# A change to a kernel

A Trainium2 kernel in raw Bass. Each change is traced through the code before it is run; then its result is given, and at the end why.

## The inputs

From the reference program:

~~~python
D_MODEL = 1024
BATCH = 1
SEQ = 512
DEPTH = 2
CONV_WIDTH = 3
A_WIDTH = D_MODEL // 2
A_HEADS = 8
B_WIDTH = D_MODEL // 2
POOL_WINDOWS = (2, 4, 8, 16)
N_POOL_GROUPS = len(POOL_WINDOWS)
POOL_GROUP = B_WIDTH // N_POOL_GROUPS
EVEN_IN = 3 * A_WIDTH + B_WIDTH
HEAD_DIM = 64
N_HEADS = D_MODEL // HEAD_DIM
DILATED_PAIRS = ((128, 1), (512, 4), (2048, 16))
N_REL_BUCKETS = 32
REL_MAX_DISTANCE = 2048
D_FF = 2816
EPS = 1e-6
MASK_VALUE = -1e30
N_EVEN = (DEPTH + 1) // 2
N_ODD = DEPTH // 2
kernel_name = "hybrid_conv_pool_dilated_attn_trunk"
_drawn_inputs = setup_inputs
def setup_inputs(seed: int = 0) -> dict:
    key = jax.random.key(seed)
    ks = jax.random.split(key, 20)
    f32 = jnp.float32
    def nrm(k, shape, scale):
        return jax.random.normal(k, shape, f32) * scale
    return {
        "x": nrm(ks[0], (BATCH, SEQ, D_MODEL), 1.0),
        "rel_bias": nrm(ks[1], (N_REL_BUCKETS, N_HEADS), 0.5),
        "even_norm": 1.0 + nrm(ks[2], (N_EVEN, D_MODEL), 0.02),
        "even_w_in": nrm(ks[3], (N_EVEN, D_MODEL, EVEN_IN), D_MODEL ** -0.5),
        "even_conv_w": nrm(ks[4], (N_EVEN, CONV_WIDTH, A_WIDTH), CONV_WIDTH ** -0.5),
        "even_pool_w": nrm(ks[5], (N_EVEN, N_POOL_GROUPS, POOL_GROUP, POOL_GROUP), POOL_GROUP ** -0.5),
        "even_pool_scale": 1.0 + nrm(ks[6], (N_EVEN, B_WIDTH), 0.02),
        "even_w_out": nrm(ks[7], (N_EVEN, D_MODEL, D_MODEL), D_MODEL ** -0.5),
        "odd_norm": 1.0 + nrm(ks[8], (N_ODD, D_MODEL), 0.02),
        "odd_w_qkv": nrm(ks[9], (N_ODD, D_MODEL, 3 * D_MODEL), D_MODEL ** -0.5),
        "odd_q_norm": 1.0 + nrm(ks[10], (N_ODD, HEAD_DIM), 0.02),
        "odd_k_norm": 1.0 + nrm(ks[11], (N_ODD, HEAD_DIM), 0.02),
        "odd_w_o": nrm(ks[12], (N_ODD, D_MODEL, D_MODEL), D_MODEL ** -0.5),
        "ffn_norm": 1.0 + nrm(ks[13], (DEPTH, D_MODEL), 0.02),
        "ffn_w_up": nrm(ks[14], (DEPTH, D_MODEL, 2 * D_FF), D_MODEL ** -0.5),
        "ffn_conv_w": nrm(ks[15], (DEPTH, CONV_WIDTH, 2 * D_FF), CONV_WIDTH ** -0.5),
        "ffn_conv_b": nrm(ks[16], (DEPTH, 2 * D_FF), 0.02),
        "ffn_w_down": nrm(ks[17], (DEPTH, D_FF, D_MODEL), D_FF ** -0.5),
    }
def setup_inputs(seed=0):
    import zlib
    import numpy as np
    out = dict(_drawn_inputs(seed))
    spreads = {}
    factors = {'even_pool_scale': 5.192,
     'odd_norm': 8.0,
     'odd_q_norm': 8.0,
     'odd_k_norm': 8.0,
     'ffn_norm': 3.309,
     'ffn_conv_b': 3.44}
    for name, (base, spread) in spreads.items():
        noise = np.random.default_rng([zlib.crc32(name.encode()), seed]).standard_normal(out[name].shape)
        drawn = base * np.exp(spread * noise) if base else spread * noise
        out[name] = __import__('jax').numpy.asarray(drawn.astype(out[name].dtype))
    for name, factor in factors.items():
        out[name] = (out[name] * factor).astype(out[name].dtype)
    return out
~~~

## The kernel

This version passes the check below. Parts that the changes do not touch are left out, as marked.

~~~python
from contextlib import ExitStack
import math
import numpy as np
import concourse.bass as bass
from concourse import mybir
F32 = mybir.dt.float32
F32R = mybir.dt.float32r
I32 = mybir.dt.int32
ALU = mybir.AluOpType
ACT = mybir.ActivationFunctionType
P = 128
SEQ = 512
D = 1024
KT = D // P
TB = SEQ // P
D_FF = 2816
FT = D_FF // P
# ... lines 18 to 31 left out
RING = 4
SLOT = KT * P
DOWN_SPLIT = (6, 6, 5, 5)
assert sum(DOWN_SPLIT) == FT
FULL = (SLOT,) * RING
DOWN = tuple(n * P for n in DOWN_SPLIT)
QKV = (6 * P,) * RING
# ... lines 39 to 50 stand in the diff
PAIRED = KT // 2 - 1
FORMS = (("upper", "lower", "a", "b", "acd", "ac", "cd", "abcd", "d"),) * 2 + (
    ("upper", "a", "b", "acd", "ac", "cd", "lower1", "lower2", "abcd", "d"),) + (
    ("upper", "lower", "a", "b", "acd", "ac", "cd", "abcd", "d"),) * 2 + (
    ("upper", "a", "b", "acd", "ac", "cd", "abcd", "d", "lower"),)
# ... lines 56 to 61 stand in the diff
C_QK = C_GAIN + 4 * KT
C_CONVA = C_QK + 2
C_PSCALE = C_CONVA + TAPS * GROUPS
C_FFN = C_PSCALE + GROUPS
C_ONE = C_FFN + 2 * FT * 8
C_HEAD = C_ONE + 1
C_INV = C_HEAD + 2
C_IDENT = C_INV + GROUPS * PAD
NPAR = C_IDENT + P
MIX = 0
# ... lines 72 to 108 left out
class Steps:
    def __init__(self, eng, sem):
        self.eng, self.sem, self.n = eng, sem, 0
    def link(self, instruction):
        self.n += 1
        instruction.then_inc(self.sem, 1)
        self.eng.wait_ge(self.sem, self.n)
def trunk(nc, xt, params, onehot, count, rel, poolw, w_in, w_out, w_up, w_down, w_qkv, w_o, out):
    bias_rows = nc.dram_tensor("bias_rows", [2 * PAIRS, NVEC], F32, kind="Internal").ap()
    with ExitStack() as ctx:
        def sb(name, shape, dt=F32):
            return ctx.enter_context(nc.sbuf_tensor(name, shape, dt))
        def sem(name):
            return ctx.enter_context(nc.semaphore(name))
        x = sb("x", [P, KT, SEQ])
        x_parts = sb("x_parts", [P, 2, KT, SEQ], F32R)
        xh, xl = x_parts[:, 0, :, :], x_parts[:, 1, :, :]
        with nc.sbuf_tensor("sums_place", [P, 2, FT, SEQ], F32) as sums_place:
            pass
        both_parts = sb("both_parts", [P, 2, FT, SEQ], F32R)
        bh, bl = both_parts[:, 0, :, :], both_parts[:, 1, :, :]
        raw = [sb(f"raw{s}", [P, SLOT]) for s in range(RING)]
        wh = [sb(f"wh{s}", [P, SLOT], F32R) for s in range(RING)]
        wl = [sb(f"wl{s}", [P, SLOT], F32R) for s in range(RING)]
# ... lines 133 to 135 left out
        rstd = sb("rstd", [P, SEQ])
        ones = sb("ones", [P, P], F32R)
        acc_sq = sb("acc_sq", [P, 2 * SEQ])
        acc, sq = acc_sq[:, 0:SEQ], acc_sq[:, SEQ:2 * SEQ]
# ... lines 140 to 143 left out
        with nc.sbuf_tensor("work", [P, 6200], F32) as work:
            pass
        t_rest = sb("t_rest", [P, 6200], F32R)
        def tiles(sizes):
            at, views = 0, []
            for n in sizes:
                views.append(work[:, at:at + n])
                at += n
            assert at <= 6200
            return views
        front = [SEQ, SEQ + 2, SEQ, SEQ, SEQ + PAD, SEQ + PAD, SEQ, SEQ, GROUPS * P]
        hs, zc, cv, ya, pin, pa, pooled, cs, poolraw, pb = tiles(front + [SEQ + PAD])
        zg0, zu0, zg1, zu1, ug, uu0, uu1, sg, hf = tiles([SEQ + 2] * 4 + [SEQ] * 5)
# ... lines 157 to 162 stand in the diff
        bv_sb = sb("bv_sb", [P, NVEC])
        rel_t = sb("rel_t", [P, BUCKETS])
        sq_first = [sq[:], pooled, cs, pin[:, PAD:]]
        nmax = sb("nmax", [P, TB])
        gate = sb("gate", [P, 1])
        spare = sb("spare", [P, 1])
        den = sb("den", [P, TB])
        rden = sb("rden", [P, TB])
        bank = [ctx.enter_context(nc.psum_tensor(f"bank{b}", [P, SEQ], F32)) for b in range(4)]
        spt = ctx.enter_context(nc.psum_tensor("spt", [P, 3 * SEQ], F32))
        obank = ctx.enter_context(nc.psum_tensor("obank", [P, SEQ], F32))
        rbank = [spt[:, 0:SEQ], spt[:, SEQ:2 * SEQ]]
        nbank = spt[:, 2 * SEQ:3 * SEQ]
        qbank, kbank = bank[2], bank[3]
        first_acc = rbank[1]
# ... lines 178 to 188 left out
        s_raw = [sem(f"s_raw{s}") for s in range(RING)]
# ... lines 190 to 193 left out
        s_hi = sem("s_hi")
        s_lo = sem("s_lo")
        s_unit = sem("s_unit")
# ... lines 197 to 223 left out
        s_z = sem("s_z")
# ... lines 225 to 261 left out
        s_traw = sem("s_traw")
        s_thi = sem("s_thi")
        s_tlo = sem("s_tlo")
        s_value = sem("s_value")
        s_copied = sem("s_copied")
        s_v = sem("s_v")
        s_kept_sum = sem("s_kept_sum")
# ... lines 269 to 274 stand in the diff
        s_upper = sem("s_upper")
        sides = [slice(0, SEQ // 2), slice(SEQ // 2, SEQ)]
        def col(c):
            return par[:, bass.ds(c, 1)] if not isinstance(c, int) else par[:, c:c + 1]
        def tile(buf, k):
            if isinstance(k, int):
                return buf[:, k, :]
            return buf[:, bass.ds(k, 1), :].rearrange("p a t -> p (a t)")
        def plain(ap):
            return ap.bitcast(F32)
        ident = par[:, C_IDENT:C_IDENT + P]
        def chunk(buf, kk):
            return buf[:].rearrange("p (j k n) -> p j k n", j=4, k=2)[:, :, kk, :]
        def half(h):
# ... lines 289 to 309 left out
        def token_done(eng, pair, t):
            if t < TB - 1:
                eng.wait_ge(s_tok, pair * (TB - 1) + t + 1)
            else:
                eng.wait_ge(s_unit, U_QKV + pair * 4 + 4)
# ... lines 315 to 326 left out
        def t_part(group, form, lo):
            buf, at = t_place(form, group[0])
# ... lines 329 to 347 left out
        def form_unit(pair, name):
            first = first_of(form_layer(pair))
# ... lines 350 to 369 left out
        chain_bank, corner_bank, right_bank, lower_bank = bank[0], bank[2], nbank, obank
        plain_bank = rbank
        side_bank = [bank[1], bank[3]]
        t4_bank, n1_bank, n2_bank = bank[3][:], nbank, obank[:]
        def form_source(pair, name):
            if name == "cd":
                return cd_sum
            piece = {"acd": "a", "ac": "c", "abcd": "b", "lower1": "lower", "lower2": "lower"}.get(name, name)
            k0 = 4 if name == "lower2" else 0
            k1 = {"upper": 8, "lower": 8, "lower1": 4, "lower2": 8}.get(name, HALVED)
            return raw[raw_place[pair, piece][0]][:, k0 * P:k1 * P].rearrange("p (k n) -> p k n", n=P)
        def form_place(pair, name, buf):
            u = form_unit(pair, name)
            return buf[u % RING][:, 0:form_source(pair, name).shape[1] * P].rearrange("p (k n) -> p k n", n=P)
# ... lines 384 to 390 stand in the diff
                if not first:
                    sp.wait_ge(s_lo, u - RING + 1)
                sp.dma_start(dst, src).then_inc(s_raw[s], 16)
            def pick(w, i):
                return w[bass.ds(i, 1)].rearrange("a p n -> (a p) n")
            def x_load(k):
                sp.dma_start(x[:, k, :], xt[:, k, :]).then_inc(s_xin[k], 16)
            def first_rows(k0, k1):
                return w_in[0:4, :, k0 * P:k1 * P].rearrange("j p n -> p j n")
            def half_load(u, kk, done):
                sp.dma_start(chunk(raw[u], kk), first_rows(2 * u + kk, 2 * u + kk + 1)).then_inc(done, 16)
            def pair_load(u):
                dst = raw[u][:].rearrange("p (j n) -> p j n", j=4)
                sp.dma_start(dst, first_rows(2 * u, 2 * u + 2)).then_inc(s_raw[u], 16)
# ... lines 405 to 415 left out
            sp.dma_start(par[:, C_FFN:], params[:, C_FFN:]).then_inc(s_par_b, 16)
            sp.dma_start(poolraw, poolw).then_inc(s_pool, 16)
            for u in range(2):
                sp.wait_ge(s_lo_a[u], 1)
            with sp.Fori(1, GROUPS) as i:
                for s in range(RING):
                    load(U_IN + i * 4 + s, s, raw[s][:], pick(w_in, i * 4 + s))
            def residual_loads(base, w):
                with sp.Fori(0, KT // RING) as i:
# ... lines 425 to 431 stand in the diff
                    at = 0
                    for s, n in enumerate(DOWN_SPLIT):
                        load(down + i * 4 + s, s, raw[s][:, 0:n * P],
                             pick(w_down[:, :, at * P:(at + n) * P], i + layer * KT))
                        at += n
            def piece_load(pair, name):
                n = upper_tile(pair) + (name in ("c", "d", "lower"))
                k0, k1 = {"a": (0, HALVED), "b": (HALVED, 2 * HALVED), "c": (0, HALVED), "d": (HALVED, 2 * HALVED),
                          "upper": (2 * HALVED, FT), "lower": (2 * HALVED, FT)}[name]
                s, _ = raw_place[pair, name]
                sp.dma_start(raw[s][:, 0:(k1 - k0) * P],
                             w_down[KT * form_layer(pair) + n][:, k0 * P:k1 * P]).then_inc(s_piece[s], 16)
            def store(n):
                sp.wait_ge(s_x, 3 * KT + n + 1)
                sp.dma_start(out[n], x[:, n, :]).then_inc(s_store, 16)
            def rest_made(pair, name):
                sp.wait_ge(s_lo, form_unit(pair, name) + 1)
            def form_loads(layer, down):
                last = last_of(layer)
                for s, name in enumerate(("upper", "lower", "a", "b")):
                    sp.wait_ge(s_lo, down + RING + s + 1)
                    piece_load(first_of(layer), name)
                for pair in range(first_of(layer), last + 1):
# ... lines 455 to 462 left out
                    if pair < last:
                        rest_made(pair, "ac")
                        piece_load(pair + 1, "upper")
                        sp.wait_ge(s_v, sum_ready(pair, "abcd"))
# ... lines 467 to 471 left out
                    elif layer == 0:
                        sp.wait_ge(s_v, sum_ready(pair, "abcd"))
# ... lines 474 to 479 left out
            sp.dma_start(bv_sb[0:2 * PAIRS, :], count).then_inc(s_setup, 16)
# ... lines 481 to 493 left out
            for n, side in enumerate(sides):
                sp.wait_ge(s_last[n], 1)
                sp.dma_start(out[KT - 1][:, side], x[:, KT - 1, side]).then_inc(s_store, 16)
            sp.wait_ge(s_store, 16 * (KT + 1))
        @block.gpsimd
        def _(pool):
            def rest(u, s, n=SLOT):
                pool.wait_ge(s_hi, u + 1)
                nc.gpsimd.tensor_tensor(wl[s][:, 0:n], raw[s][:, 0:n], plain(wh[s][:, 0:n]),
                                        ALU.subtract).then_inc(s_lo, 1)
# ... lines 504 to 510 left out
            pool.wait_ge(s_hi, 1)
            rest_first(0, 1).then_inc(s_lo, 1)
# ... lines 513 to 532 left out
        def _(act):
# ... lines 534 to 538 left out
            def ahead(base, i, j, sizes=FULL):
                s = (j + 3) % RING
                round_unit(base // RING + i + (j + 3) // RING, s, n=sizes[s],
                           missing=FORM_ROUNDS if base >= U_QKV else 0)
# ... lines 543 to 552 left out
            def round_x(norm, k):
                act.wait_ge(s_x, k + ((norm - 1) * KT + 1))
                nc.scalar.activation(tile(xh, k), tile(x, k), ACT.Copy,
                                     scale=col(k + (C_GAIN + norm * KT))).then_inc(s_xh, 1)
# ... lines 557 to 560 left out
            def keep_rstd(spreads):
                act.wait_ge(s_bc, spreads)
                nc.scalar.activation(rstd[:], nbank, ACT.Copy).then_inc(s_rstd, 1)
# ... lines 564 to 571 left out
            act.wait_ge(s_raw[0], 16)
            round_chunk(0, 1).then_inc(s_hi, 1)
# ... lines 574 to 579 left out
            act.wait_ge(s_raw[1], 16)
            round_chunk(1, 1).then_inc(s_hi, 1)
# ... lines 582 to 595 left out
            nc.scalar.activation(ones[:], spread(col(C_ONE), [[0, P]]), ACT.Copy).then_inc(s_ones, 1)
            act.wait_ge(s_pool, 16)
            nc.scalar.activation(bh[:, POOLW, :], poolraw, ACT.Copy).then_inc(s_pwh, 1)
            for g in range(GROUPS):
# ... lines 600 to 607 left out
                nc.scalar.activation(cv, zc[:, 2:], ACT.Copy,
                                     scale=col(C_CONVA + TAPS * g + 2)).then_inc(s_cv, 1)
# ... lines 610 to 614 left out
                nc.scalar.activation(bh[:, MIX + g, :], ya, ACT.Copy).then_inc(s_yah, 1)
# ... lines 616 to 620 left out
                nc.scalar.activation(bh[:, POOLED + g, :], pooled, ACT.Copy).then_inc(s_pdh, 1)
            for g in range(GROUPS):
                act.wait_ge(s_yb, g + 1)
                nc.scalar.activation(bh[:, MIX + GROUPS + g, :], in_bank[(4 * GROUPS - 4 + g) % len(in_bank)], ACT.Copy,
                                     scale=col(C_PSCALE + g)).then_inc(s_ybh, 1)
            def residual(norm, base):
                steps = range(KT) if norm == 1 else (None, 3, 4, None, None, 5, 6, 7)
                for n, m in enumerate(steps):
                    if m is not None:
                        ahead(base, m // RING, m % RING)
                    if n:
                        prep(norm, n - 1)
                prep(norm, KT - 1)
# ... lines 634 to 665 stand in the diff
                act.wait_ge(s_h, (layer + 1) * FT)
                nc.scalar.activation(bh[:, FT - 1, :], hf, ACT.Copy).then_inc(s_hh, 1)
                paired_down(layer, down)
            def round_form(pair, name):
                if name in SUMS:
                    act.wait_ge(s_v, sum_ready(pair, name))
                else:
                    s, landed = raw_place[pair, "lower" if name in ("lower1", "lower2") else name]
                    act.wait_ge(s_piece[s], landed)
                act.wait_ge(s_unit, form_unit(pair, name) - RING + 1)
                nc.scalar.activation(form_place(pair, name, wh), form_source(pair, name),
                                     ACT.Copy).then_inc(s_hi, 1)
            def low_copies(g):
                group = T_GROUPS[g % len(T_GROUPS)]
                for n, (lower, right, b) in enumerate(((0, 1, n2_bank), (1, 1, t4_bank), (0, 0, n1_bank),
# ... lines 681 to 685 left out
                    nc.scalar.activation(t_sums(b, group), plain(h_part(group, lower, right, 1)),
                                         ACT.Copy).then_inc(s_copied, 1)
            def round_t(g):
                group = T_GROUPS[g % len(T_GROUPS)]
                for form, made, b in ((T3, 1, rstd), (N1, 3, n1_bank), (N2, 4, n2_bank), (T4, 4, t4_bank)):
                    act.wait_ge(s_traw, 4 * g + made)
                    nc.scalar.activation(t_part(group, form, 0).bitcast(F32R), t_sums(b, group),
                                         ACT.Copy).then_inc(s_thi, 1)
            def keep_sum(pair, name, dst):
                act.wait_ge(s_unit, form_unit(pair, name) + 1)
                nc.scalar.activation(dst, in_halves(chain_bank), ACT.Copy).then_inc(s_kept_sum, 1)
# ... lines 697 to 709 left out
            def paired_down(layer, down):
                first, last, t = first_of(layer), last_of(layer), layer * len(T_GROUPS)
# ... lines 712 to 786 left out
            def round_weights(pair, s):
                first = U_QKV + pair * RING
# ... lines 789 to 925 left out
        def _(dve):
            steps = Steps(dve, s_small)
            link = steps.link
# ... lines 929 to 1013 left out
            def bias_vectors():
# ... lines 1015 to 1017 left out
                nc.vector.tensor_tensor(near, near, rel_t[heads, 0:BUCKETS // 2], ALU.add).then_inc(s_bv, 1)
                for bucket, at, end in RUNS:
                    far = bv_sb[heads, P - 1 + at:P - 1 + end]
                    nc.vector.tensor_scalar(far, far, rel_t[heads, bucket:bucket + 1], None, ALU.add).then_inc(s_bv, 1)
            def rest_pool_weights():
                dve.wait_ge(s_pwh, 1)
                nc.vector.tensor_tensor(bl[:, POOLW, :], poolraw, plain(bh[:, POOLW, :]),
                                        ALU.subtract).then_inc(s_pwl, 1)
            dve.wait_ge(s_rstd, 1)
            for g in range(GROUPS):
                def scaled(dst, j):
                    if g == 0 and j < 3:
                        dve.wait_ge(s_first, j + 1)
                    else:
                        dve.wait_ge(s_unit, U_IN + 4 * g + j + 1)
# ... lines 1033 to 1036 left out
                nc.vector.tensor_tensor(zc[:, 2:], hs, cs, ALU.mult).then_inc(s_zc, 1)
# ... lines 1038 to 1043 left out
                nc.vector.tensor_tensor(ya, cs, cv, ALU.mult).then_inc(s_ya, 1)
                dve.wait_ge(s_yah, g + 1)
                nc.vector.tensor_tensor(bl[:, MIX + g, :], ya, plain(bh[:, MIX + g, :]),
                                        ALU.subtract).then_inc(s_yal, 1)
# ... lines 1048 to 1059 left out
                nc.vector.tensor_tensor(pooled[:, 0:PAD], small[:, 0, :], pin[:, PAD:2 * PAD],
                                        ALU.subtract).then_inc(s_pd, 1)
                dve.wait_ge(s_pdh, g + 1)
                nc.vector.tensor_tensor(bl[:, POOLED + g, :], pooled, plain(bh[:, POOLED + g, :]),
                                        ALU.subtract).then_inc(s_pdl, 1)
                if g == 0:
                    rest_pool_weights()
            for g in range(GROUPS):
                dve.wait_ge(s_ybh, g + 1)
                nc.vector.scalar_tensor_tensor(bl[:, MIX + GROUPS + g, :], in_bank[(4 * GROUPS - 4 + g) % len(in_bank)], col(C_PSCALE + g),
                                               plain(bh[:, MIX + GROUPS + g, :]),
                                               ALU.mult, ALU.subtract).then_inc(s_ybl, 1)
            def add_residual(n, used, block_bank, done=s_unit):
                dve.wait_ge(done, used)
                nc.vector.tensor_tensor(tile(x, n), block_bank, tile(x, n), ALU.add).then_inc(s_x, 1)
# ... lines 1075 to 1083 left out
                        add_residual(n, base + n + 1, (wo_bank if phase == 2 else out_bank)[n])
                    if n:
                        prep(phase + 1, n - 1)
                prep(phase + 1, KT - 1)
                rest_of_squares(phase + 1)
                wide_rsqrt(phase + 1)
            def ffn(layer, up, down):
# ... lines 1091 to 1106 stand in the diff
                                u, z[:, tap:tap + SEQ], col(i * 16 + (c + 4 * n + tap)), u,
# ... lines 1108 to 1113 stand in the diff
                    if not isinstance(f, int) or f > 1:
                        dve.wait_ge(s_hl, f - 1)
                    nc.vector.tensor_tensor(hf, sg, uu[j], ALU.mult).then_inc(s_h, 1)
                def rest(f, k):
                    dve.wait_ge(s_hh, f)
# ... lines 1119 to 1125 stand in the diff
                rest((layer + 1) * FT, FT - 1)
                paired_down(layer, down)
            def t_forms(g):
                group = T_GROUPS[g % len(T_GROUPS)]
                def value(n, dst, lower, right, low):
                    dve.wait_ge(s_copied, 4 * g + n + 1)
                    nc.vector.tensor_tensor(dst, plain(h_part(group, lower, right, 0)), low,
                                            ALU.add).then_inc(s_value, 1)
                h12, h21 = t_sums(acc, group), t_sums(sq, group)
                h22 = t4 = t_sums(t4_bank, group)
                h11 = n1 = t_sums(n1_bank, group)
                n2, t3 = t_sums(n2_bank, group), t_sums(rstd, group)
                value(0, h12, 0, 1, n2)
                value(1, h22, 1, 1, h22)
                dve.wait_ge(s_value, 4 * g + 2)
                nc.vector.tensor_tensor(t3, h22, h12, ALU.subtract).then_inc(s_traw, 1)
# ... lines 1142 to 1144 left out
                nc.vector.scalar_tensor_tensor(n2, t3, -1.0, h11, ALU.mult, ALU.subtract).then_inc(s_traw, 1)
                nc.vector.tensor_tensor(n1, h11, h12, ALU.subtract).then_inc(s_traw, 1)
# ... lines 1147 to 1149 left out
                nc.vector.scalar_tensor_tensor(t4, n2, -1.0, h21, ALU.mult, ALU.subtract).then_inc(s_traw, 1)
                for form, rounded, src in ((N1, 2, n1), (N2, 3, n2), (T3, 1, t3), (T4, 4, t4)):
                    dve.wait_ge(s_thi, 4 * g + rounded)
                    nc.vector.tensor_tensor(t_part(group, form, 1).bitcast(F32R), src, t_part(group, form, 0),
                                            ALU.subtract).then_inc(s_tlo, 1)
            def weight_sum(pair, name):
                def piece(which):
                    return form_source(pair, {"a": "a", "b": "b", "c": "ac", "d": "d"}[which])
                if name == "cd":
# ... lines 1159 to 1161 left out
                    if pair > first_of(form_layer(pair)):
                        dve.wait_ge(s_lo, form_unit(pair - 1, "cd") + 1)
                    dst, one, two = cd_sum, piece("c"), piece("d")
                elif name == "ac":
# ... lines 1166 to 1168 left out
                    dst, one, two = piece("c"), piece("a"), piece("c")
                elif name == "acd":
                    dve.wait_ge(s_lo, form_unit(pair, "a") + 1)
                    dve.wait_ge(s_v, sum_ready(pair, "ac"))
                    dst, one, two = piece("a"), cd_sum, piece("a")
                else:
                    dve.wait_ge(s_lo, form_unit(pair, "b") + 1)
                    dve.wait_ge(s_v, sum_ready(pair, "acd"))
                    dst, one, two = piece("b"), piece("a"), piece("b")
                nc.vector.tensor_tensor(dst, one, two, ALU.add).then_inc(s_v, 1)
# ... lines 1179 to 1182 left out
            def done(pair, name):
                dve.wait_ge(s_unit, form_unit(pair, name) + 1)
            def joined(dst, b, kept):
                return nc.vector.tensor_tensor(dst, in_halves(b), kept, ALU.add).then_inc(s_joined, 1)
            def halves(buf):
                return buf[:, 0, :], buf[:, 1, :]
            left, right = sides
            def rest_form(pair, name):
                u = form_unit(pair, name)
                dve.wait_ge(s_hi, u + 1)
                dve.wait_ge(s_lo, u)
                nc.vector.tensor_tensor(form_place(pair, name, wl), form_source(pair, name),
                                        plain(form_place(pair, name, wh)), ALU.subtract).then_inc(s_lo, 1)
            def upper_left(pair):
# ... lines 1197 to 1200 left out
                fold(upper_tile(pair), left, halves(kept_up), ALU.add).then_inc(s_upper, 1)
            def lower_right(pair):
# ... lines 1203 to 1207 left out
                fold(upper_tile(pair) + 1, right, halves(in_halves(corner_bank)), ALU.subtract).then_inc(s_corner, 1)
# ... lines 1209 to 1301 left out
            def paired_down(layer, down):
                first, last, t = first_of(layer), last_of(layer), layer * len(T_GROUPS)
# ... lines 1304 to 1459 left out
        def _(pe):
            mm = nc.tensor.matmul
# ... lines 1462 to 1466 left out
            def unit_ready(u):
                pe.wait_ge(s_lo, u + 1)
            def project(dst, u, s, buf_h=xh, buf_l=xl, at=0):
                unit_ready(u)
                for k in range(KT):
                    last = product(dst, s, k, buf_h[:, at + k, :], buf_l[:, at + k, :], k == 0, k == KT - 1)
                last.then_inc(s_unit, 1)
# ... lines 1474 to 1489 left out
            def first_two(norm, u, late=False):
                for k in range(KT):
# ... lines 1492 to 1494 left out
                    for n in range(2):
# ... lines 1496 to 1498 left out
                        if k == KT - 1:
                            last.then_inc(s_unit, 1)
# ... lines 1501 to 1507 left out
            for k in range(KT - 2):
                early = k < 4 and k % 2 == 0
# ... lines 1510 to 1512 left out
                else:
                    pe.wait_ge(s_hi, k // 2 + 1)
# ... lines 1515 to 1525 left out
                if k % 2:
                    last.then_inc(s_unit, 1)
            def first_end(j):
# ... lines 1529 to 1532 left out
                last.then_inc(s_first if j < 3 else s_unit, 1)
# ... lines 1534 to 1546 left out
            last.then_inc(s_unit, 1)
# ... lines 1548 to 1552 left out
            def out_tile(k):
                for n in range(2):
                    last = product(rbank[n], n, k, bh[:, MIX + k, :], bl[:, MIX + k, :], k == 0, k == KT - 1)
                    if k == KT - 1:
                        last.then_inc(s_unit, 1)
# ... lines 1558 to 1561 left out
            for g in range(GROUPS):
# ... lines 1563 to 1565 left out
                w = slice(g * P, (g + 1) * P)
                moving = (bh[:, POOLED + g, :], bl[:, POOLED + g, :])
                mm(pool_bank, bh[:, POOLW, w], moving[0], start=True, stop=False)
                mm(pool_bank, bh[:, POOLW, w], moving[1], start=False, stop=False)
                mm(pool_bank, bl[:, POOLW, w], moving[0], start=False, stop=True).then_inc(s_yb, 1)
            for g in range(GROUPS):
                pe.wait_ge(s_ybl, g + 1)
                out_tile(GROUPS + g)
            for n in range(2, KT):
                if n >= 4:
                    pe.wait_ge(s_x, n - 3)
                project(out_bank[n], U_OUT + n, n % RING, bh, bl, MIX)
            def up_part(j, k0, k1):
# ... lines 1579 to 1584 stand in the diff
                first_two(norm, up, late)
                if late:
                    unit_ready(up + 2)
                    wide_stats(norm)
                    up_part(2, 0, KT).then_inc(s_unit, 1)
# ... lines 1590 to 1596 stand in the diff
                def down_block(i, j, first=False):
                    k = 0
                    for s, count_ in enumerate(DOWN_SPLIT):
                        unit_ready(i * 8 + (down + 4 * j + s))
                        if first:
                            pe.wait_ge(s_hl, layer * FT + k + count_)
                        for at in range(count_):
                            last = product(rbank[j], s, at, bh[:, k, :], bl[:, k, :], k == 0, k == FT - 1)
                            k += 1
                        last.then_inc(s_unit, 1)
# ... lines 1607 to 1610 left out
            def halved(pair, name, b, parts, start):
# ... lines 1612 to 1615 left out
                for i in range(HALVED):
                    w = slice(i * P, (i + 1) * P)
                    moving = parts(i)
                    mm(wide, wh[s][:, w], moving, start=start and i == 0, stop=False,
                       skip_group_check=True)
                    last = mm(b[:, 0:SIDE], wl[s][:, w], moving[:, 0, :], start=False, stop=i == HALVED - 1,
                              skip_group_check=True)
                last.then_inc(s_unit, 1)
            def hidden_parts(lower, right):
                return lambda i: both_parts[:, :, i + HALVED * lower, right * SIDE:(right + 1) * SIDE]
            def t_parts(form):
                def parts(i):
                    buf, at = t_place(form, i)
                    return buf[:, at:at + SEQ].bitcast(F32R).rearrange(
                        "p (w n) -> p w n", w=2)
                return parts
            def plain_tiles(pair, name, b):
# ... lines 1633 to 1638 left out
                last.then_inc(s_unit, 1)
# ... lines 1640 to 1665 left out
                    plain_tiles(pair, "lower", plain_bank[1])
# ... lines 1667 to 1882 left out
            hi, lo = bh[:, MIX + KT - 1, :], bl[:, MIX + KT - 1, :]
# ... lines 1884 to 1920 left out
def kernel(x, rel_bias, even_norm, even_w_in, even_conv_w, even_pool_w, even_pool_scale, even_w_out,
# ... lines 1922 to 1928 left out
    up = np.stack([column_tiles(w) for w in a(ffn_w_up)])
# ... lines 1930 to 1951 left out
~~~

## The check

Each version is built for the chip and then run in the instruction-level simulator with its race detector on. The run must end, and the outputs must be finite and agree with the reference within bounds. A version can fail by a data race, a semaphore race, a deadlock, NaN or inf, wrong values, a read of memory that it has not written, or a refusal by the build. The simulator fills memory that was never written with NaN and refuses most reads of bytes that still belong to an earlier tile.

## Change 1, to the kernel above

~~~diff
--- before.py
+++ after.py
@@ -39,12 +39,12 @@
 U_IN = 0
 U_OUT = U_IN + 4 * GROUPS
 U_UP0 = U_OUT + KT
-U_DOWN0 = U_UP0 + 2 * FT
+U_DOWN0 = U_UP0 + 2 * FT + 2 * 4
 U_FORM0 = U_DOWN0 + 8
 U_QKV = U_FORM0 + 28
 U_WO = U_QKV + 4 * PAIRS
 U_UP1 = U_WO + KT
-U_DOWN1 = U_UP1 + 2 * FT
+U_DOWN1 = U_UP1 + 2 * FT + 2 * 4
 U_FORM1 = U_DOWN1 + 8
 assert all(u % RING == 0 for u in (U_OUT, U_UP0, U_DOWN0, U_FORM0, U_QKV, U_WO, U_UP1, U_DOWN1, U_FORM1))
 HALVED = 7
@@ -56,6 +56,14 @@
 FORM_ROUNDS = 7
 SIDED = 2
 SIDE = SEQ // 2
+UP_FORMED = (6, 7, 10, 11)
+UP_HALF = KT // 2
+UP_FREE = FT - 2 * UP_HALF
+UP_LOOP = 6
+def up_unit(layer, f):
+    return (U_UP0, U_UP1)[layer] + 2 * f + 2 * sum(g < f for g in UP_FORMED)
+def up_count(layer, f):
+    return layer * len(UP_FORMED) + UP_FORMED.index(f)
 T3, N2, N1, T4 = range(4)
 T_GROUPS = ((0, 1), (2, 3), (4, 5), (6,))
 C_GAIN = 0
@@ -157,6 +165,11 @@
         zg, zu, uu = [zg0, zg1], [zu0, zu1], [uu0, uu1]
         sc, t0, t1, qk0, qk1, qksq = tiles([SCORES] + [SEQ] * 2 + [TB * 2 * P] * 3)
         toep, qk = [t0, t1], [qk0, qk1]
+        up_used = 4 * (SEQ + 2) + 5 * SEQ
+        x_forms = work[:, up_used:up_used + 4 * SIDE]
+        x_gained = [work[:, up_used + 4 * SIDE:up_used + 4 * SIDE + SEQ], acc]
+        form_kept = [[work[:, up_used + (3 * n + m) * SIDE:up_used + (3 * n + m + 1) * SIDE] for m in range(3)]
+                     for n in range(2)]
         left_over = sq[:]
         guess_all = tiles([4 * (SEQ + 2), SEQ, SEQ])[2]
         acc_h, acc_l = bh[:, FT - 1, :], bl[:, FT - 1, :]
@@ -269,6 +282,15 @@
         s_joined = sem("s_joined")
         s_plain = sem("s_plain")
         s_corner = sem("s_corner")
+        s_wsum = sem("s_wsum")
+        s_cd = sem("s_cd")
+        s_xval = sem("s_xval")
+        s_xform = sem("s_xform")
+        s_xform_h = sem("s_xform_h")
+        s_xform_l = sem("s_xform_l")
+        s_form = sem("s_form")
+        s_form_kept = sem("s_form_kept")
+        s_form_add = sem("s_form_add")
         s_whole = sem("s_whole")
         s_side = [sem("s_side_left"), sem("s_side_right")]
         s_piece = [sem(f"s_piece{s}") for s in range(RING)]
@@ -384,7 +406,15 @@
         SUMS = {"cd": 1, "ac": 2, "acd": 3, "abcd": 4}
         def sum_ready(pair, name):
             return 4 * (pair - 1) + SUMS[name]
+        up_banks = ([rbank[0][:, 0:SIDE], rbank[1][:, 0:SIDE], nbank[:, 0:SIDE], obank[:, 0:SIDE]],
+                    [b[:, 0:SIDE] for b in bank])
+        def x_form(k, n, lo):
+            return (bh, bl)[lo][:, UP_FREE + 2 * k + n // 2, n % 2 * SIDE:(n % 2 + 1) * SIDE]
+        def x_form_place(k, buf):
+            return buf[:, UP_FREE + 2 * k:UP_FREE + 2 * k + 2, :].rearrange("p a t -> p (a t)")
         block = ctx.enter_context(nc.Block())
+        def raw_count(u):
+            return 16 * (u // RING + 1 - (FORM_ROUNDS if u >= U_QKV else 0))
         @block.sync
         def _(sp):
             def load(u, s, dst, src, first=False):
@@ -425,7 +455,19 @@
                     for s in range(RING):
                         load(base + i * 4 + s, s, raw[s][:], pick(w, i * 4 + s))
             def ffn_loads(layer, up, down):
-                with sp.Fori(0, FT // 2) as i:
+                with sp.Fori(0, UP_FORMED[0] // 2) as i:
+                    for s in range(RING):
+                        load(up + i * 4 + s, s, raw[s][:], pick(w_up, i * 4 + (layer * 2 * FT + s)))
+                for f in range(UP_FORMED[0], 2 * UP_LOOP):
+                    u = up_unit(layer, f)
+                    formed = f in UP_FORMED
+                    if f - 1 in UP_FORMED:
+                        sp.wait_ge(s_raw[3], raw_count(up_unit(layer, f - 1) + 3))
+                    for n in range(2):
+                        at = u + n * (1 + formed)
+                        load(at, at % RING, raw[at % RING][:], w_up[layer * 2 * FT + 2 * f + n])
+                up += 2 * len(UP_FORMED)
+                with sp.Fori(UP_LOOP, FT // 2) as i:
                     for s in range(RING):
                         load(up + i * 4 + s, s, raw[s][:], pick(w_up, i * 4 + (layer * 2 * FT + s)))
                 with sp.Fori(0, 2) as i:
@@ -634,32 +676,80 @@
                 act.wait_ge(s_acc, (norm + 1) * (KT + 1))
                 nc.scalar.activation(acc_h, acc[:], ACT.Copy).then_inc(s_acc_h, 1)
             def ffn(layer, up, down):
-                def hidden(i, j, first=False, early=False):
+                def hidden(i, j, first=False, early=False, shift=0):
                     f = i * 2 + (layer * FT + j)
                     c = C_FFN + layer * FT * 8 + j * 8
+                    tile_no = i * 2 + j if isinstance(i, int) else None
+                    here = tile_no in UP_FORMED
+                    after = tile_no is not None and tile_no + 1 in UP_FORMED
+                    lead = tile_no is not None and not after and tile_no + 2 in UP_FORMED
+                    follow = up_unit(layer, tile_no + 1) if here or after or lead else 0
                     if first:
                         for n in range(3):
                             ahead(up, 0, n)
+                    elif after:
+                        round_up(follow + 2)
+                        if not here:
+                            round_up(follow + 3)
+                    elif here:
+                        round_up(up_unit(layer, tile_no + 2))
                     elif not early:
-                        ahead(up, i, 2 * j)
+                        ahead(up + shift, i, 2 * j)
                     act.wait_ge(s_z, f * 2 + 1)
                     if not first:
                         act.wait_ge(s_silu, f)
                     nc.scalar.activation(ug, zg[j][:, 2:], ACT.Identity, bias=col(i * 16 + (c + 3)),
                                          scale=col(i * 16 + (c + 2))).then_inc(s_id, 1)
-                    if not first:
-                        ahead(up, i, 2 * j + 1)
+                    if after:
+                        keep_form(tile_no + 1, 0)
+                        if here:
+                            round_up(follow + 3)
+                    elif not first and not here:
+                        ahead(up + shift, i, 2 * j + 1)
                     act.wait_ge(s_z, f * 2 + 2)
                     nc.scalar.activation(uu[j], zu[j][:, 2:], ACT.Identity, bias=col(i * 16 + (c + 7)),
                                          scale=col(i * 16 + (c + 6))).then_inc(s_id, 1)
                     if not first:
                         act.wait_ge(s_h, f)
                         nc.scalar.activation(tile(bh, i * 2 + (j - 1)), hf, ACT.Copy).then_inc(s_hh, 1)
+                    if after:
+                        keep_form(tile_no + 1, 1)
+                        round_up(follow + 4)
                     act.wait_ge(s_t0, f * 2 + 1)
                     nc.scalar.activation(sg, ug, ACT.Silu).then_inc(s_silu, 1)
+                    if after:
+                        round_up(follow + 5)
+                        keep_form(tile_no + 1, 2)
+                    if lead:
+                        round_up(up_unit(layer, tile_no + 2) + 1)
+                    if tile_no is not None and tile_no < UP_HALF:
+                        k = tile_no
+                        act.wait_ge(s_xform, 4 * (layer * UP_HALF + k + 1))
+                        nc.scalar.activation(x_form_place(k, bh), x_forms, ACT.Copy).then_inc(s_xform_h, 1)
+                def round_up(u):
+                    if u in [up_unit(layer, f) + 2 for f in UP_FORMED]:
+                        f = [f for f in UP_FORMED if up_unit(layer, f) + 2 == u][0]
+                        act.wait_ge(s_cd, up_count(layer, f) + 1)
+                    act.wait_ge(s_raw[u % RING], raw_count(u))
+                    act.wait_ge(s_unit, u - RING + 1)
+                    nc.scalar.activation(wh[u % RING][:], raw[u % RING][:], ACT.Copy).then_inc(s_hi, 1)
+                def keep_form(f, n):
+                    g = up_count(layer, f)
+                    if n < 2:
+                        act.wait_ge(s_form, 4 * g + n + 1)
+                    else:
+                        act.wait_ge(s_form, 4 * g + 3)
+                    if g > 1:
+                        act.wait_ge(s_form_add, 5 * (g - 1))
+                    nc.scalar.activation(form_kept[f % 2][n], up_banks[f % 2][0],
+                                         ACT.Copy).then_inc(s_form_kept, 1)
                 hidden(0, 0, True)
                 hidden(0, 1, early=True)
-                with act.Fori(1, FT // 2) as i:
+                for n in range(1, UP_LOOP):
+                    for j in range(2):
+                        hidden(n, j, shift=2 * sum(g < 2 * n for g in UP_FORMED))
+                up += 2 * len(UP_FORMED)
+                with act.Fori(UP_LOOP, FT // 2) as i:
                     hidden(i, 0)
                     hidden(i, 1)
                 ahead(down, 0, 0, DOWN)
@@ -1091,16 +1181,26 @@
                 for buf in zg + zu:
                     link(nc.vector.memset(buf[:, 0:2], 0.0))
                 dve.wait_ge(s_rstd, layer + 2)
-                def hidden(i, j, first=False):
+                def hidden(i, j, first=False, shift=0):
                     f = i * 2 + (layer * FT + j)
                     c = C_FFN + layer * FT * 8 + j * 8
-                    for n, buf in enumerate((zg[j], zu[j])):
-                        dve.wait_ge(s_unit, i * 4 + (up + 2 * j + n + 1))
-                        nc.vector.tensor_tensor(buf[:, 2:], bank[2 * j + n][:], rstd[:],
-                                                ALU.mult).then_inc(s_z, 1)
+                    tile_no = i * 2 + j if isinstance(i, int) else None
+                    ahead_two = tile_no is not None and tile_no + 2 in UP_FORMED
+                    if tile_no in UP_FORMED:
+                        late_quarters(tile_no)
+                    else:
+                        for n, buf in enumerate((zg[j], zu[j])):
+                            dve.wait_ge(s_unit, i * 4 + (up + shift + 2 * j + n + 1))
+                            nc.vector.tensor_tensor(buf[:, 2:], bank[2 * j + n][:], rstd[:],
+                                                    ALU.mult).then_inc(s_z, 1)
                     if not first:
                         finish(f, 1 - j)
                     for tap, done, before in ((1, s_t1, s_id), (0, s_t0, s_t1)):
+                        if tap == 0:
+                            if tile_no is not None and tile_no + 1 in UP_FORMED:
+                                first_quarter(tile_no + 1)
+                            if ahead_two:
+                                weight_sums(tile_no + 2, 0)
                         for n, (z, u) in enumerate(((zg[j], ug), (zu[j], uu[j]))):
                             dve.wait_ge(before, f * 2 + (n + 1))
                             nc.vector.scalar_tensor_tensor(
@@ -1108,6 +1208,81 @@
                                 ALU.mult, ALU.add).then_inc(done, 1)
                     if not first:
                         rest(f, i * 2 + (j - 1))
+                    if ahead_two:
+                        weight_sums(tile_no + 2, 1)
+                    if tile_no is not None and tile_no <= UP_HALF:
+                        if tile_no:
+                            rest_of_form(tile_no - 1)
+                        if tile_no < UP_HALF:
+                            forms_of_x(tile_no)
+                def forms_of_x(k):
+                    for n in range(2):
+                        at = k + n * UP_HALF
+                        nc.vector.tensor_scalar(x_gained[n], x[:, at, :], col(C_GAIN + (2 * layer + 1) * KT + at),
+                                                None, ALU.mult).then_inc(s_xval, 1)
+                    dve.wait_ge(s_xval, 2 * (layer * UP_HALF + k + 1))
+                    (h11, h12), (h21, h22) = [[v[:, side] for side in sides] for v in x_gained]
+                    t3, n2, n1, t4 = [x_forms[:, n * SIDE:(n + 1) * SIDE] for n in range(4)]
+                    done = 4 * (layer * UP_HALF + k)
+                    nc.vector.tensor_tensor(n1, h11, h12, ALU.subtract).then_inc(s_xform, 1)
+                    nc.vector.tensor_tensor(t3, h22, h12, ALU.subtract).then_inc(s_xform, 1)
+                    dve.wait_ge(s_xform, done + 1)
+                    nc.vector.scalar_tensor_tensor(n2, n1, -1.0, h22, ALU.mult, ALU.subtract).then_inc(s_xform, 1)
+                    dve.wait_ge(s_xform, done + 3)
+                    nc.vector.scalar_tensor_tensor(t4, n2, -1.0, h21, ALU.mult, ALU.subtract).then_inc(s_xform, 1)
+                def rest_of_form(k):
+                    dve.wait_ge(s_xform_h, layer * UP_HALF + k + 1)
+                    nc.vector.tensor_tensor(x_form_place(k, bl), x_forms, plain(x_form_place(k, bh)),
+                                            ALU.subtract).then_inc(s_xform_l, 1)
+                    dve.wait_ge(s_xform_l, layer * UP_HALF + k + 1)
+                def weight_sums(f, part):
+                    u = up_unit(layer, f)
+                    half = UP_HALF * P
+                    a, b = raw[0][:, 0:half], raw[0][:, half:]
+                    c, d = raw[2][:, 0:half], raw[2][:, half:]
+                    ac_, acd_ = raw[1][:, half:], raw[1][:, 0:half]
+                    if part == 0:
+                        for n in range(0, RING, 2):
+                            dve.wait_ge(s_raw[n], raw_count(u + n))
+                        dve.wait_ge(s_lo, u - 2)
+                        nc.vector.tensor_tensor(ac_, a, c, ALU.add).then_inc(s_wsum, 1)
+                        dve.wait_ge(s_wsum, up_count(layer, f) + 1)
+                        nc.vector.tensor_tensor(acd_, ac_, d, ALU.add).then_inc(s_raw[1], 16)
+                    else:
+                        dve.wait_ge(s_raw[1], raw_count(u + 1))
+                        nc.vector.tensor_tensor(c, c, d, ALU.add).then_inc(s_cd, 1)
+                        dve.wait_ge(s_lo, u)
+                        nc.vector.tensor_tensor(raw[3][:, 0:half], acd_, b, ALU.add).then_inc(s_raw[3], 16)
+                def quarter(f, n, right):
+                    return (zg, zu)[n][f % 2][:, 2 + right * SIDE:2 + (right + 1) * SIDE]
+                def first_quarter(f):
+                    g, u = up_count(layer, f), up_unit(layer, f)
+                    q = quarter(f, 0, 0)
+                    dve.wait_ge(s_unit, u + 1)
+                    dve.wait_ge(s_form_kept, 3 * g + 1)
+                    nc.vector.tensor_tensor(q, up_banks[f % 2][1], form_kept[f % 2][0],
+                                            ALU.add).then_inc(s_form_add, 1)
+                    dve.wait_ge(s_form_add, 5 * g + 1)
+                    link(nc.vector.tensor_tensor(q, q, rstd[:, sides[0]], ALU.mult))
+                def late_quarters(f):
+                    g, u = up_count(layer, f), up_unit(layer, f)
+                    _, right_b, ac_b, d_b = up_banks[f % 2]
+                    _, two, three = form_kept[f % 2]
+                    gate_r, up_l, up_r = quarter(f, 0, 1), quarter(f, 1, 0), quarter(f, 1, 1)
+                    dve.wait_ge(s_unit, u + 2)
+                    dve.wait_ge(s_form_kept, 3 * g + 3)
+                    nc.vector.tensor_tensor(up_l, ac_b, two, ALU.add).then_inc(s_form_add, 1)
+                    nc.vector.tensor_tensor(up_r, ac_b, three, ALU.add).then_inc(s_form_add, 1)
+                    dve.wait_ge(s_form, 4 * g + 4)
+                    nc.vector.tensor_tensor(gate_r, right_b, three, ALU.add).then_inc(s_form_add, 1)
+                    dve.wait_ge(s_form_add, 5 * g + 4)
+                    nc.vector.tensor_tensor(gate_r, gate_r, rstd[:, sides[1]], ALU.mult).then_inc(s_z, 1)
+                    link(nc.vector.scalar_tensor_tensor(up_r, up_r, -1.0, rstd[:, sides[1]], ALU.mult, ALU.mult))
+                    dve.wait_ge(s_unit, u + RING)
+                    nc.vector.tensor_tensor(up_l, up_l, d_b, ALU.add).then_inc(s_form_add, 1)
+                    dve.wait_ge(s_form_add, 5 * g + 5)
+                    nc.vector.scalar_tensor_tensor(up_l, up_l, -1.0, rstd[:, sides[0]], ALU.mult,
+                                                   ALU.mult).then_inc(s_z, 1)
                 def finish(f, j):
                     dve.wait_ge(s_silu, f)
                     dve.wait_ge(s_t0, f * 2)
@@ -1119,7 +1294,11 @@
                     nc.vector.tensor_tensor(tile(bl, k), hf, plain(tile(bh, k)), ALU.subtract).then_inc(s_hl, 1)
                 hidden(0, 0, True)
                 hidden(0, 1)
-                with dve.Fori(1, FT // 2) as i:
+                for n in range(1, UP_LOOP):
+                    for j in range(2):
+                        hidden(n, j, shift=2 * sum(g < 2 * n for g in UP_FORMED))
+                up += 2 * len(UP_FORMED)
+                with dve.Fori(UP_LOOP, FT // 2) as i:
                     hidden(i, 0)
                     hidden(i, 1)
                 finish((layer + 1) * FT, 1)
@@ -1579,6 +1758,38 @@
                 for k in range(k0, k1):
                     last = product(bank[j][:], j, k, xh[:, k, :], xl[:, k, :], k == 0, k == KT - 1)
                 return last
+            def formed_product(u, half, b, parts, start):
+                s = u % RING
+                for i in range(UP_HALF):
+                    w = slice((half * UP_HALF + i) * P, (half * UP_HALF + i + 1) * P)
+                    hi, lo = parts(i)
+                    mm(b, wh[s][:, w], hi, start=start and i == 0, stop=False, skip_group_check=True)
+                    mm(b, wh[s][:, w], lo, start=False, stop=False, skip_group_check=True)
+                    last = mm(b, wl[s][:, w], hi, start=False, stop=i == UP_HALF - 1, skip_group_check=True)
+                return last
+            def formed_up(layer, f):
+                u, g = up_unit(layer, f), up_count(layer, f)
+                total, right_b, ac_b, d_b = up_banks[f % 2]
+                def block_of(lower, right):
+                    return lambda i: (xh[:, i + UP_HALF * lower, sides[right]], xl[:, i + UP_HALF * lower, sides[right]])
+                def form(n):
+                    return lambda i: (x_form(i, n, 0), x_form(i, n, 1))
+                pe.wait_ge(s_z, 2 * layer * FT + 2 * (f - 1))
+                unit_ready(u)
+                formed_product(u, 0, total, block_of(0, 0), True).then_inc(s_form, 1)
+                formed_product(u, 1, right_b, block_of(1, 0), True).then_inc(s_unit, 1)
+                pe.wait_ge(s_xform_l, UP_HALF * (layer + 1))
+                unit_ready(u + 1)
+                pe.wait_ge(s_form_kept, 3 * g + 1)
+                formed_product(u + 1, 0, total, form(1), False).then_inc(s_form, 1)
+                formed_product(u + 1, 1, ac_b, form(0), True).then_inc(s_unit, 1)
+                unit_ready(u + 2)
+                pe.wait_ge(s_form_kept, 3 * g + 2)
+                formed_product(u + 2, 0, total, form(2), False).then_inc(s_form, 1)
+                unit_ready(u + 3)
+                pe.wait_ge(s_form_add, 5 * g + 1)
+                formed_product(u + 3, 0, right_b, block_of(1, 1), True).then_inc(s_form, 1)
+                formed_product(u + 2, 1, d_b, form(3), True).then_inc(s_unit, 2)
             def ffn(layer, up, down):
                 norm = 2 * layer + 1
                 late = layer == 1
@@ -1590,7 +1801,19 @@
                 else:
                     project(bank[2][:], up + 2, 2)
                 project(bank[3][:], up + 3, 3)
-                with pe.Fori(1, FT // 2) as i:
+                for f in range(2, 2 * UP_LOOP):
+                    if f in UP_FORMED:
+                        formed_up(layer, f)
+                        continue
+                    if f - 1 in UP_FORMED:
+                        pe.wait_ge(s_form_kept, 3 * (up_count(layer, f - 1) + 1))
+                    for n in range(2):
+                        j = f % 2 * 2 + n
+                        behind = f - 1 in UP_FORMED and n or f - 2 in UP_FORMED
+                        pe.wait_ge(s_z, 2 * layer * FT + 2 * f + n - 3 + (2 - n if behind else 0))
+                        project(bank[j][:], up_unit(layer, f) + n, j)
+                up += 2 * len(UP_FORMED)
+                with pe.Fori(UP_LOOP, FT // 2) as i:
                     for j in range(4):
                         pe.wait_ge(s_z, i * 4 + (layer * 2 * FT + j - 3))
                         project(bank[j][:], i * 4 + (up + j), j)
~~~

### Trace

1. Hunks in order.
- Constants: each up projection gains 8 units (52 in all), which moves `U_DOWN0` and `U_DOWN1`. `up_unit` and `up_count` are new.
- Views in `work`: `x_forms`, `x_gained`, `form_kept`, with `acc` reused.
- Nine new semaphores.
- `up_banks`, `x_form`: views of `rbank`, `nbank`, `obank`, `bank` and of `bh`/`bl` tiles 14 to 21; `raw_count`: the value of `s_raw` for a unit.
- SP: tiles 0-5 looped, 6-11 unrolled, 12-21 looped.
- Act: `hidden` re-sequenced; `round_up` and `keep_form` added.
- DVE: forms of x, weight sums, quarters; DVE also increments `s_raw[1]` and `s_raw[3]`.
- PE: `formed_up`, unrolled tiles 2-11, then the loop from 6.

2. Unit numbers, relative to the layer's base. f=6: 12; f=7: 16; f=8: 20; f=9: 22; f=10: 24; f=11: 28; f=12: 32. A formed tile takes four units, and the later loops start at 24 + 8 = 32. 52 is a multiple of 4, so the assert on `RING` holds.

3. Space in `work`. `up_used` = 4·514 + 5·512 = 4616. `x_forms` ends at 5640 and `x_gained[0]` at 6152. `form_kept` spans 6·256 = 1536 columns and also ends at 6152, inside 6200. It overlaps `x_forms`. The last reader of `x_forms` is `rest_of_form(3)`, in DVE tile 4. The first write is `keep_form(6, 0)` in Act tile 5, after the wait on tile 5's `s_z`, which DVE increments later than that read and after its own `s_xform_l` wait. That overlap is ordered.

4. Could the two sources of `s_raw[1]` and `s_raw[3]` confuse a wait? The DVE increment for unit 25 follows `dve.wait_ge(s_lo, u - 2)`, that is 22, so unit 21, the previous DMA into slot 1, is finished. DMA 35 into slot 3 waits `s_lo` 32, after unit 31 was consumed. The increments of each counter are in sequence.

5. Deadlock around f=6 and f=7. Act tile 5 rounds 14 and 15, keeps form 0, rounds 16 and 17, then keeps form 2. Unit 15 comes from `weight_sums(6, 1)` in DVE tile 4. Unit 17 comes from `weight_sums(7, 0)` in DVE tile 5, whose loads 16 and 18 need `s_raw[3]` for unit 15 and `s_lo` 13 and 15. All of these have arrived or can arrive. PE's unit 13 needs `s_xform_l` 4, from DVE tile 4. `first_quarter(6)` needs only `keep_form(6, 0)`, which Act issues before its `s_t0` wait. PE's last product increments `s_unit` by 2, so Act's round of 18 (`s_unit` 15) passes at 16. No cycle is found here.

6. PE from a formed tile to an ordinary one, f=7 to f=8. f=7 uses `bank[0..3]` as total, right_b, ac_b and d_b. Before f=8, `pe.wait_ge(s_form_kept, 3 * (up_count(layer, f - 1) + 1))` gives 6, so Act's third copy out of `bank[0]` is finished. The `behind` term gives `s_z` ≥ 16+n-3+2-n = 15. Tile 7's first `s_z` is the 15th and comes from the `gate_r` multiply, which follows the read of right_b. So `bank[0]` and `bank[1]` are safe. For f=9 the wait is 17, past d_b's read.

7. The same transition from f=11 to f=12. f=11 is odd and formed, so it also uses `bank[0..3]`. f=12 is not in `range(2, 2 * UP_LOOP)`; it is the first trip of `with pe.Fori(UP_LOOP, FT // 2) as i`, whose only explicit wait is `pe.wait_ge(s_z, i * 4 + (layer * 2 * FT + j - 3))`. In layer 0 at i=6 this is 21, 22, 23 and 24 for j=0 to 3. Tile 10 supplies 21 and 22, and tile 11 supplies 23 and 24. There is no `s_form_kept` wait. Does anything else hold PE back?

8. `project` also waits `unit_ready`: `s_lo` 33 for unit 32. In Act tile 10, with `follow` = 28, the order is `round_up(30)`, `keep_form(11, 0)`, `round_up(31)`, `keep_form(11, 1)`, `round_up(follow + 4)` = 32, Silu, `round_up(follow + 5)` = 33, and only then `keep_form(11, 2)`. Thus both units are rounded before the third copy, and Pool's remainders depend on those rounds alone.

9. `bank[0]`: `keep_form(11, 2)` reads `up_banks[1][0]` after `s_form` 4·3+3 = 15. PE raises that with unit 30's first half, then issues the right_b and d_b products and `project(bank[0][:], 32, 0)`. Its waits are `s_z` 21 (tile 10's `gate_r`) and `s_lo` 33. Neither follows Act's copy, so PE's write and Act's read are unordered.

10. `bank[1]`: DVE's `late_quarters(11)` reads right_b in `nc.vector.tensor_tensor(gate_r, right_b, three, ALU.add)`, and only afterwards raises `s_z` to 23. PE's project of unit 33 waits `s_z` 22, which tile 10 meets. So PE may overwrite right_b before or during that read; 23 would have been needed. For `bank[2]` the wait of 23 follows ac_b's reads, and for `bank[3]` 24 follows d_b's. Two of the four banks are unprotected. The Trainium skill's page on PSUM says two engines on one bank and quadrant at once are a collision the chip does not arbitrate, so waiting is the kernel's job.

11. The SP side has the same boundary. Load 20 is preceded by `sp.wait_ge(s_raw[3], raw_count(...))` because f-1 = 7. Load 32 is in the loop and waits only `s_lo` 29. It overwrites `raw[0]`, whose second half b is read by `weight_sums(11, 1)` in DVE tile 9. Unit 28 is rounded in Act tile 9 after `keep_form(10, 1)`, and nothing on that path waits for DVE's sum. DVE's own wait is only `s_lo` 28. The DMA write and DVE's read are therefore unordered too, although in time the slow Pool subtraction would often hide it.

12. Remaining places. New operands are legal: GpSimd gets no PSUM operand, each new DVE instruction has at most one PSUM tensor, and the matmul outputs are 256 columns within one bank. `x_form` tiles 14 to 21 are written before `s_xform_l` 4, and hidden tiles reach bh 14 only at tile 15, after f=11's products. Pool's loop lies in left-out lines; its unit range presumably follows the constants, but that is not visible.

13. Weighing. Build and progress look sound up to tile 11. At the exit of the unrolled part, the waits that cover a formed predecessor are absent for f=12, on both SP and PE: `raw[0]` and `raw[1]` against DVE, `bank[0]` against Act and `bank[1]` against DVE. They are missing on every schedule, so a detector of unordered accesses should report a data race before any output is compared. Wrong values from an overwritten right_b would come only later.

Verdict before the run: it fails with a data race (chance of passing: 6 in 100).

### Result

The version failed with a data race.

~~~text
RaceCondition: Single-core race (core 0)
WRITE(raw0) without proper synchronization with prior op READ(raw0) which is DVE instruction #277, but this WRITE is only synchronized with DVE instructions through #272. The current op is SDMA packets on HWDGE queue of SP (qSPDynamicHW) engines 0,1,2,3,4,5,6,7,8,9,10,11,12,13,14,15 (#62 on engine 0).
Prior Instruction I-3537 : DVE TensorTensor wait:S[s_lo]>=50 out=[dt.float32@raw1_set+512:[[1024, 128], [1, 512]]] in=[dt.float32@raw0_set:[[1024, 128], [1, 512]], dt.float32@raw2_set:[[1024, 128], [1, 512]]] op=AluOpType.add  update:S[s_wsum]++1
Current Instruction I-252 :  SP DMACopy out=[dt.float32@raw0_set:[[1024, 128], [1, 1024]], R64[SP_bcreg0_lo:SP_bcreg0_hi]] in=[dt.float32@w_up_set:R[SP_tmp_250][[1024, 128], [1, 1024]], R64[SP_bcreg0_lo:SP_bcreg0_hi]] queue=qSPDynamicHW mode=Copy oob_is_err=True cce_op=AluOpType.bypass single_packet=False ant_dge_precooked=True  update:S[s_raw0]+=16
~~~

## Trying a fix

Step 11 found it: the looped load of unit 56 (its 32) into raw0 lacks the `s_raw[3]` wait. The message names `a + c` for tile 11 (`s_lo` 50), DVE #277, beyond the synchronized #272. Steps 9 and 10 show PE's same slip, mended too.

~~~diff
--- before.py
+++ after.py
@@ -468,4 +468,5 @@
                         load(at, at % RING, raw[at % RING][:], w_up[layer * 2 * FT + 2 * f + n])
                 up += 2 * len(UP_FORMED)
+                sp.wait_ge(s_raw[3], raw_count(up_unit(layer, 2 * UP_LOOP - 1) + 3))
                 with sp.Fori(UP_LOOP, FT // 2) as i:
                     for s in range(RING):
@@ -1814,4 +1815,6 @@
                         project(bank[j][:], up_unit(layer, f) + n, j)
                 up += 2 * len(UP_FORMED)
+                pe.wait_ge(s_form_kept, 3 * (up_count(layer, 2 * UP_LOOP - 1) + 1))
+                pe.wait_ge(s_z, 2 * layer * FT + 4 * UP_LOOP - 1)
                 with pe.Fori(UP_LOOP, FT // 2) as i:
                     for j in range(4):
~~~

`s_raw[3]` is raised by DVE's last sum for tile 11, after all its reads of `raw[0]`. PE waits for Act's third copy and for `s_z` 23, past the `right_b` read. None of these events needs unit 56 or PE's next product, so no cycle appears. The risk is a second fault in layer 1 or on left-out lines, such as attention's use of `work`. A pass is more likely than not. Chance of passing: 69 in 100.

The patched version passed the check.

The pass confirms that the `s_raw[3]` wait orders the load of unit 56 behind DVE's reads; the patched version was not run on a chip. It cures the fault. The PE waits, for races that no run reported, are not proven by a run of their own. `s_z` 23 stands before j = 0, though `bank[0]` does not need it: a wait for it before j = 1 would do for `bank[1]`, and j = 2 waits for it already.

The try says that none of the events waited for needs unit 56. That holds for `s_raw[3]` alone. Act's `keep_form(11, 2)` stands after its rounds of units 56 and 57, so `s_form_kept` 12, and with it `s_z` 23, needs both loads. No cycle follows, since neither those loads nor those rounds wait for a product of PE's remaining loop.

## Why change 1 failed

A write must be synchronized with the earlier read. Before the change, `s_lo` was enough for the looped up-projection loads: Act's rounding and the remainder after it were the readers of a slot. The change added DVE as a reader, and the remainder of tile 11's first unit, which the load of unit 56 waits for, does not wait for DVE's sums of that tile. On a chip the DMA could replace weights before the sum. The Trainium skill's big-picture page calls unsynced access to the same memory a real hazard.

The trace in hindsight. Step 11 decided it. It named the read of b in `weight_sums(11, 1)`; the reported read is the one of a in part 0, under the same missing wait.

Step 11, "DVE's own wait is only `s_lo` 28": part 1 also waits for `s_raw[1]`, and the reported read waits for 26 (50 absolute).

Step 5, "`first_quarter(6)` needs only `keep_form(6, 0)`": it also waits for `s_unit` at `u + 1`, 13.

Step 12 guessed at Pool's left-out loop.

The `bank[0]` and `bank[1]` races of steps 9 and 10 were reported by no run. The patched version lacks them: before its loop PE waits for `s_form_kept` 12 and `s_z` 23 in layer 0.

To carry over. When part of a loop is unrolled to carry extra waits after special iterations, check on every engine that the first trip of the remaining loop does not itself follow a special iteration without those waits or another order that covers the same accesses.
